# A change to a kernel

A Trainium2 kernel in Tile for eight cores. Each change is traced through the code before it is run; then its result is given, and at the end why.

## The inputs

From the reference program:

~~~python
D_MODEL = 1024
BATCH = 1
SEQ = 256
DEPTH = 2
HEAD_DIM = D_MODEL // 8
DILATED_CONFIGS = ((128, 1), (512, 4), (2048, 16))
N_GROUPS = len(DILATED_CONFIGS)
N_SLOT_HEADS = 4
N_ATTN_HEADS = N_GROUPS * N_SLOT_HEADS
QKV_WIDTH = 3 * N_ATTN_HEADS * HEAD_DIM
ATTN_WIDTH = N_SLOT_HEADS * HEAD_DIM
N_MEM = 256
N_MEM_HEADS = 4
MEM_WIDTH = N_MEM_HEADS * HEAD_DIM
N_FOURIER_GROUPS = 4
FOURIER_GROUP_DIM = HEAD_DIM
FOURIER_WIDTH = N_FOURIER_GROUPS * FOURIER_GROUP_DIM
MIX_WIDTH = ATTN_WIDTH + MEM_WIDTH
D_FF = ((8 * D_MODEL // 3 + 255) // 256) * 256
N_EXPERTS = 8
TOP_K = 2
D_FF_EXPERT = 7 * D_MODEL // 2
ALPHA = (2.0 * DEPTH) ** 0.25
BETA = (8.0 * DEPTH) ** -0.25
LN_EPS = 1e-5
NEG_INF = -1e30
N_EVEN = (DEPTH + 1) // 2
N_ODD = DEPTH // 2
kernel_name = "hybrid_dilated_fourier_memory_moe_encoder"
~~~

The reference program's inputs, by name, type and shape, before any split over the cores:

~~~text
x: bfloat16 [1, 256, 1024]
mem: bfloat16 [1, 256, 1024]
a_w_in: bfloat16 [1, 1024, 5120]
a_w_mem_kv: bfloat16 [1, 1024, 1024]
a_w_out: bfloat16 [1, 1024, 1024]
a_ln1_g: bfloat16 [1, 1024]
a_ln1_b: bfloat16 [1, 1024]
a_ffn_gate: bfloat16 [1, 1024, 2816]
a_ffn_up: bfloat16 [1, 1024, 2816]
a_ffn_down: bfloat16 [1, 2816, 1024]
a_ln2_g: bfloat16 [1, 1024]
a_ln2_b: bfloat16 [1, 1024]
b_w_in: bfloat16 [1, 1024, 1024]
b_fourier_g: bfloat16 [1, 4, 128]
b_w_mem_kv: bfloat16 [1, 1024, 1024]
b_w_out: bfloat16 [1, 1024, 1024]
b_ln1_g: bfloat16 [1, 1024]
b_ln1_b: bfloat16 [1, 1024]
b_router_w: bfloat16 [1, 1024, 8]
b_router_b: bfloat16 [1, 8]
b_moe_gate: bfloat16 [1, 8, 1024, 3584]
b_moe_up: bfloat16 [1, 8, 1024, 3584]
b_moe_down: bfloat16 [1, 8, 3584, 1024]
b_ln2_g: bfloat16 [1, 1024]
b_ln2_b: bfloat16 [1, 1024]
~~~

## The kernel

This version passes the check below. Parts that the changes do not touch are left out, as marked.

~~~python
import numpy as np
import concourse.bass as bass
from concourse import mybir
F32 = mybir.dt.float32
BF = mybir.dt.bfloat16
I32 = mybir.dt.int32
ALU = mybir.AluOpType
AF = mybir.ActivationFunctionType
AX = mybir.AxisListType
GROUPS = [list(range(8))]
ALL = ("core_a", "core_b", "hbm")
ALPHA = float(4.0 ** 0.25)
EPS = 1e-5
BIG = 1e34
def input_shard_spec():
    return {
        "a_ffn_gate": (None, None, ALL),
        "a_ffn_up": (None, None, ALL),
        "a_ffn_down": (None, ALL, None),
        "b_moe_gate": (None, ALL, None, None),
        "b_moe_up": (None, ALL, None, None),
        "b_moe_down": (None, ALL, None, None),
    }
def _bf16(a):
    import ml_dtypes
    return np.ascontiguousarray(a).astype(ml_dtypes.bfloat16)
def _constants():
    p = np.arange(128)
    ident = np.eye(128, dtype=np.float32)
# ... lines 30 to 71 left out
def kernel(tc, ins, outs):
# ... lines 73 to 76 left out
    cst_core_f = nc.inline_tensor(core_f_np, name="cst_core_f")
    V, A, P, S, G = nc.vector, nc.scalar, nc.tensor, nc.sync, nc.gpsimd
    pid = nc.partition_id()
    ismem = nc.snap((pid + 2) // 8, min_val=0, max_val=1)
    par = nc.snap(pid % 2, min_val=0, max_val=1)
    grp = nc.snap(pid % 4, min_val=0, max_val=3)
    half = nc.snap(pid // 4, min_val=0, max_val=1)
    from contextlib import ExitStack
    with ExitStack() as es:
        es.enter_context(tc.manual_schedule(engines={mybir.EngineType.SP, mybir.EngineType.Activation}))
        keep = es.enter_context(tc.sbuf_pool(name="keep", bufs=1))
        psp = es.enter_context(tc.psum_pool(name="psp", bufs=4))
        def pbig():
            return psp.tile([128, 512], F32, tag="big", name="pbig")
        def ph():
            return psp.tile([128, 512], F32, tag="h", name="ph")
        def phb():
            return psp.tile([128, 1024], BF, tag="h", name="phb")
        cmn = keep.tile([128, 1154], BF, name="cmn")
        cb = keep.tile([128, 1024], BF, name="cb")
        cf = keep.tile([128, 152], F32, name="cf")
# ... lines 98 to 102 left out
        BLK, XO = 24576, 6 * 24576 + 16384
        arena = es.enter_context(tc.sbuf_pool(name="arena", bufs=1))
        cur = {}
        def at(region, shape, dt, name):
            n = int(np.prod(shape[1:])) * (2 if dt == BF else 4)
            o = cur.get(region, region)
            cur[region] = o + (n + 31) // 32 * 32
            return arena.tile(shape, dt, name=name, offset=o)
        wg = [arena.tile([128, 8, 512], BF, name=f"wg{j}", offset=j * BLK) for j in range(4)]
        wu = [arena.tile([128, 8, 512], BF, name=f"wu{j}", offset=j * BLK + 8192) for j in range(4)]
        wd = [arena.tile([128, 4, 1024], BF, name=f"wd{j}", offset=j * BLK + 16384) for j in range(4)]
        R4, R5, R6, RX = 4 * BLK, 5 * BLK, 6 * BLK, XO + 8192
        gb = keep.tile([128, 72], F32, name="gb")
        ones = keep.tile([128, 128], F32, name="ones")
        V.memset(ones[:], 1.0 / 1024.0)
        zeros = keep.tile([128, 128], BF, name="zeros")
        V.memset(zeros[:], 0.0)
        epsc = keep.tile([128, 1], F32, name="epsc")
        V.memset(epsc[:], EPS)
        xres = keep.tile([128, 8, 32], F32, name="xres")
        k2T = keep.tile([128, 256], BF, name="k2T")
        v2 = keep.tile([128, 2, 128], BF, name="v2")
        w2in = at(XO, [128, 8, 256], BF, "w2in")
        w2out = at(XO, [128, 2, 1024], BF, "w2out")
        rw = keep.tile([128, 8, 8], BF, name="rw")
        rwf = keep.tile([128, 8, 8], F32, name="rwf")
        src = keep.tile([128, 8, 8, 32], BF, name="src")
        recv = keep.tile([128, 8, 256], BF, name="recv")
        every = keep.tile([128, 8, 256], BF, name="every")
        lgx = keep.tile([8, 8, 32], F32, name="lgx")
        lgs = keep.tile([8, 32], F32, name="lgs")
        pay = keep.tile([128, 256], BF, name="pay")
        zt = keep.tile([128, 8, 32], F32, name="zt")
        sq = keep.tile([128, 8, 32], F32, name="sq")
        st = keep.tile([128, 64], F32, name="st")
        ms = keep.tile([128, 64], F32, name="ms")
        tm = keep.tile([128, 64], F32, name="tm")
        queue = []
        def pump(n, after):
            for _ in range(min(n, len(queue))):
                for d in queue.pop(0)():
                    if after is not None:
                        tc.add_manual_dep(d.ins, after.ins.name, mybir.DependencyInfo(
                            mybir.DependencyClass.Sync, mybir.DependencyReason.DATA), reason="pace")
        def rsqrt(o, i):
            A.activation(out=o, in_=i, func=AF.Ln, bias=epsc[:, 0:1], scale=1.0)
            A.activation(out=o, in_=o, func=AF.Exp, scale=-0.5)
        def table(silu):
            A.preload_act_table_set("silu_and_others" if silu else "natural_log_exp_and_others")
        def a2a():
            with tc.collective(replica_groups=GROUPS, shared_outs=[recv[:]], sems=1) as cc:
                (sem,) = cc.sems
                inc = cc.remote_dma_broadcast_einops(
                    recv[:], src[:].rearrange("p s b t -> p s (b t)"), remote_sem=sem,
                    rearrange="R p S f -> S p R f")
                cc.wait_inc(sem, inc, acquire=[recv[:]])
        def ag(dst, s, pat="R p f -> S p R f"):
            with tc.collective(replica_groups=GROUPS, shared_outs=[dst], sems=1) as cc:
                (sem,) = cc.sems
                inc = cc.remote_dma_broadcast_einops(dst, s, remote_sem=sem, repeat=pat)
                cc.wait_inc(sem, inc, acquire=[dst])
        def agx(extra=False):
            dst = every[:].rearrange("p b (r t) -> p b r t", r=8)
            with tc.collective(replica_groups=GROUPS, shared_outs=[every[:], lgx[:]] if extra else [every[:]],
                               sems=2 if extra else 1) as cc:
                if extra:
                    inc2 = cc.remote_dma_broadcast_einops(lgx[:], lgs[:], remote_sem=cc.sems[1],
                                                          repeat="R p f -> S p R f")
                inc = cc.remote_dma_broadcast_einops(dst, pay[:, 0:256].rearrange("p (b t) -> p b t", b=8),
                                                     remote_sem=cc.sems[0], repeat="R p b t -> S p b R t")
                if extra:
                    cc.wait_inc(cc.sems[1], inc2, acquire=[lgx[:]])
                cc.wait_inc(cc.sems[0], inc, acquire=[every[:]])
        def layernorm(gi, bi, want_bf=True):
            ps = pbig()
            for r in range(8):
                P.matmul(ps[:, 0:256], lhsT=ident, rhs=recv[:, r, :], start=r == 0, stop=r == 7)
            zf = zt[:].rearrange("p b t -> p (b t)")
            V.scalar_tensor_tensor(out=zf, in0=xres[:].rearrange("p b t -> p (b t)"), scalar=ALPHA,
                                   in1=ps[:, 0:256], op0=ALU.mult, op1=ALU.add)
            A.activation(out=sq[:].rearrange("p b t -> p (b t)"), in_=zf, func=AF.Square)
            V.tensor_reduce(out=st[:, 0:32], in_=zt[:].rearrange("p b t -> p t b"), axis=AX.X, op=ALU.add)
            V.tensor_reduce(out=st[:, 32:64], in_=sq[:].rearrange("p b t -> p t b"), axis=AX.X, op=ALU.add)
            p2 = pbig()
            P.matmul(p2[:, 0:64], lhsT=ones[:], rhs=st[:], start=True, stop=True)
            V.tensor_copy(ms[:], p2[:, 0:64])
            V.tensor_tensor(out=tm[:, 0:32], in0=ms[:, 0:32], in1=ms[:, 0:32], op=ALU.mult)
            V.tensor_tensor(out=tm[:, 32:64], in0=ms[:, 32:64], in1=tm[:, 0:32], op=ALU.subtract)
            rsqrt(tm[:, 0:32], tm[:, 32:64])
            bc = lambda ap: ap.unsqueeze(1).to_broadcast([128, 8, 32])
            bg = lambda ap: ap.unsqueeze(2).to_broadcast([128, 8, 32])
            V.tensor_tensor(out=sq[:], in0=zt[:], in1=bc(ms[:, 0:32]), op=ALU.subtract)
            V.tensor_tensor(out=zt[:], in0=sq[:], in1=bc(tm[:, 0:32]), op=ALU.mult)
            V.tensor_tensor(out=sq[:], in0=zt[:], in1=bg(gb[:, gi * 8:gi * 8 + 8]), op=ALU.mult)
            last = None
            if want_bf:
                last = V.tensor_tensor(out=pay[:, 0:256].rearrange("p (b t) -> p b t", b=8), in0=sq[:],
                                in1=bg(gb[:, bi * 8:bi * 8 + 8]), op=ALU.add)
            V.tensor_tensor(out=xres[:], in0=sq[:], in1=bg(gb[:, bi * 8:bi * 8 + 8]), op=ALU.add)
            return last
        def final():
            fin = arena.tile([32, 1024], BF, name="fin", offset=2 * BLK)
            for j in range(2):
                pt = ph()
                for i in range(4):
                    b = 4 * j + i
                    P.transpose(pt[0:32, i * 128:(i + 1) * 128], xres[:, b, :], identf)
                if j == 0:
                    V.tensor_copy(fin[:, 0:512], pt[0:32, :])
                else:
                    A.activation(out=fin[:, 512:1024], in_=pt[0:32, :], func=AF.Copy)
            allf = arena.tile([32, 8, 1024], BF, name="allf", offset=BLK)
            ag(allf[:], fin[:])
            S.dma_start(out=outs[0][0].rearrange("(r p) d -> p r d", p=32), in_=allf[:])
        def evac_y(j, ps):
            o = src[:, :, 2 * j:2 * j + 2, :].rearrange("p s b t -> p b s t")
            i = ps[:].rearrange("p (b s t) -> p b s t", b=2, s=8)
            if j % 2 == 0:
                return V.tensor_copy(o, i)
            return A.activation(out=o, in_=i, func=AF.Copy)
        if True:
            xr = at(R4, [128, 2, 1024], BF, "xr")
            mr = at(R4, [128, 2, 1024], BF, "mr")
            wq = at(R4, [128, 8, 256], BF, "wq")
            wk = at(R4, [128, 8, 256], BF, "wk")
            wv = at(R4, [128, 8, 256], BF, "wv")
            wo = at(R5, [128, 2, 1024], BF, "wo")
            w2kv = at(R5, [128, 8, 256], BF, "w2kv")
            gr = at(R6, [72, 128], BF, "gr")
            V.memset(gr[:], 0.0)
            fg = at(R6, [128, 8, 352], BF, "fg")
            fu = at(R6, [128, 8, 352], BF, "fu")
            fd = at(RX, [128, 3, 1024], BF, "fd")
            table(False)
            win = ins["a_w_in"][0].rearrange("(c p) f -> p c f", p=128)
            wmk = ins["a_w_mem_kv"][0].rearrange("(c p) f -> p c f", p=128)
            S.dma_start(out=xr[:], in_=ins["x"][0].rearrange("(t p) d -> p t d", p=128))
            S.dma_start(out=cmn[:], in_=cst_common[:, :])
            S.dma_start(out=wq[:], in_=win[:, :, bass.ds(pid * 256 + ismem * 3072, 256)])
            S.dma_start(out=mr[:], in_=ins["mem"][0].rearrange("(t p) d -> p t d", p=128))
            S.dma_start(out=wk[:], in_=win[:, :, bass.ds(pid * 256 + 1536, 256)], cond=pid < 6,
                        bounds_check="skip_entire_dma")
            S.dma_start(out=wk[:], in_=wmk[:, :, bass.ds(par * 256, 256)], cond=pid >= 6,
                        bounds_check="skip_entire_dma")
            S.dma_start(out=cf[:], in_=cst_core_f[bass.ds(pid, 1), :, :].rearrange("o p f -> (o p) f"))
            S.dma_start(out=cb[:], in_=cst_core_b[bass.ds(pid, 1), :, :].rearrange("o p f -> (o p) f"))
            S.dma_start(out=wv[:], in_=win[:, :, bass.ds(pid * 256 + 3072, 256)], cond=pid < 6,
                        bounds_check="skip_entire_dma")
            S.dma_start(out=wv[:], in_=wmk[:, :, bass.ds(par * 256 + 512, 256)], cond=pid >= 6,
                        bounds_check="skip_entire_dma")
            S.dma_start(out=wo[:], in_=ins["a_w_out"][0, bass.ds(par * 256 + ismem * 512, 256), :].rearrange(
                "(c p) d -> p c d", p=128))
            mg = ins["b_moe_gate"][0, 0].rearrange("(c p) f -> p c f", p=128)
            mu = ins["b_moe_up"][0, 0].rearrange("(c p) f -> p c f", p=128)
            md = ins["b_moe_down"][0, 0].rearrange("(c p) d -> p c d", p=128)
            wkv = ins["b_w_mem_kv"][0].rearrange("(c p) f -> p c f", p=128)
            w2i = ins["b_w_in"][0].rearrange("(c p) f -> p c f", p=128)
            def dma(out, in_):
                return lambda: [S.dma_start(out=out, in_=in_)]
            def vectors():
                r = []
                for i, k in enumerate(("a_ln1_g", "a_ln1_b", "a_ln2_g", "a_ln2_b", "b_ln1_g", "b_ln1_b", "b_ln2_g",
                                       "b_ln2_b")):
                    r.append(S.dma_start(out=gr[i * 8:(i + 1) * 8, :], in_=ins[k][0].rearrange("(b p) -> b p", p=128)))
                r.append(S.dma_start(out=gr[64:65, 0:8], in_=ins["b_router_b"][:, :]))
                r.append(S.dma_start(out=gr[65:66, :], in_=ins["b_fourier_g"][0, bass.ds(grp, 1), :]))
                return r
            def pair(t, w, lo):
                return lambda: [S.dma_start(out=t[:, :, i * 128:(i + 1) * 128],
                                            in_=w[:, :, bass.ds(grp * 128 + i * 512, 128)]) for i in lo]
            def w2o():
                return [S.dma_start(out=w2out[:, i, :], in_=ins["b_w_out"][0, bass.ds(grp * 128 + i * 512, 128), :])
                        for i in range(2)]
            queue += [vectors,
                     dma(fg[:], ins["a_ffn_gate"][0].rearrange("(c p) f -> p c f", p=128)),
                     dma(fu[:], ins["a_ffn_up"][0].rearrange("(c p) f -> p c f", p=128)),
                     pair(w2kv, wkv, (0,)), pair(w2kv, wkv, (1,)),
                     dma(fd[:, 0:2, :], ins["a_ffn_down"][0, 0:256, :].rearrange("(c p) d -> p c d", p=128)),
                     dma(fd[0:96, 2, :], ins["a_ffn_down"][0, 256:352, :]),
                     pair(w2in, w2i, (0,)), pair(w2in, w2i, (1,)), w2o,
                     dma(rw[:], ins["b_router_w"][0].rearrange("(c p) e -> p c e", p=128))]
            def block(j):
                if j == 4:
                    for i in (4, 5, 6):
                        wg.append(arena.tile([128, 8, 512], BF, name=f"wg{i}", offset=i * BLK))
                        wu.append(arena.tile([128, 8, 512], BF, name=f"wu{i}", offset=i * BLK + 8192))
                        if i < 6:
                            wd.append(arena.tile([128, 4, 1024], BF, name=f"wd{i}", offset=i * BLK + 16384))
                q = [lambda: dma(wg[j][:], mg[:, :, j * 512:(j + 1) * 512])(),
                     lambda: dma(wu[j][:], mu[:, :, j * 512:(j + 1) * 512])()]
                if j < 6:
                    q.append(lambda: dma(wd[j][:], md[:, j * 4:(j + 1) * 4, :])())
                return q
            for j in range(4):
                queue += block(j)
            xmT = at(R5, [128, 2, 8, 256], BF, "xmT")
            for i, r in ((0, xr), (1, mr)):
                for t in range(2):
                    pt = phb()
                    for c in range(8):
                        P.transpose(pt[:, c * 128:(c + 1) * 128], r[:, t, c * 128:(c + 1) * 128], ident)
                    o = xmT[:, i, :, t * 128:(t + 1) * 128]
                    iv = pt[:].rearrange("p (c f) -> p c f", c=8)
                    if t == 0:
                        V.tensor_copy(o, iv)
                    else:
                        A.activation(out=o, in_=iv, func=AF.Copy)
            V.tensor_copy(xres[:], xmT[:, 0, :, bass.ds(pid * 32, 32)])
            qT = at(R5, [128, 2, 256], BF, "qT")
            kT = at(R5, [128, 2, 256], BF, "kT")
            vv = at(R5, [128, 2, 256], BF, "vv")
            pq = pbig()
            for h in range(2):
                for c in range(8):
                    P.matmul(pq[:, h * 256:(h + 1) * 256], lhsT=wq[:, c, h * 128:(h + 1) * 128],
                             rhs=xmT[:, 0, c, :], start=c == 0, stop=c == 7)
            A.activation(out=qT[:].rearrange("p h f -> p (h f)"), in_=pq[:], func=AF.Copy, scale=float(128 ** -0.5))
            pk = pbig()
            for h in range(2):
                for c in range(8):
                    P.matmul(pk[:, h * 256:(h + 1) * 256], lhsT=wk[:, c, h * 128:(h + 1) * 128],
                             rhs=xmT[:, bass.ds(ismem, 1), c, :].rearrange("p o f -> p (o f)"), start=c == 0, stop=c == 7)
            V.tensor_copy(kT[:].rearrange("p h f -> p (h f)"), pk[:])
            pv = pbig()
            for t in range(2):
                for c in range(8):
                    P.matmul(pv[:, t * 256:(t + 1) * 256],
                             lhsT=xmT[:, bass.ds(ismem, 1), c, t * 128:(t + 1) * 128].rearrange("p o f -> p (o f)"),
                             rhs=wv[:, c, :], start=c == 0, stop=c == 7)
            A.activation(out=vv[:].rearrange("p t f -> p (t f)"), in_=pv[:], func=AF.Copy)
            sc = at(R4, [128, 2, 2, 256], F32, "sc")
            pr = at(R5, [128, 2, 2, 256], BF, "pr")
            ml = at(R6, [128, 8], F32, "ml")
            nm = at(R6, [128, 4], F32, "nm")
            for t in range(2):
                s_ = pbig()
                for h in range(2):
                    P.matmul(s_[:, h * 256:(h + 1) * 256], lhsT=qT[:, h, t * 128:(t + 1) * 128], rhs=kT[:, h, :],
                             start=True, stop=True)
                for h in range(2):
                    V.scalar_tensor_tensor(out=sc[:, t, h, :], in0=cb[:, t * 256:(t + 1) * 256], scalar=cf[:, h:h + 1],
                                           in1=s_[:, h * 256:(h + 1) * 256], op0=ALU.mult, op1=ALU.add)
                V.tensor_reduce(out=ml[:, t * 2:t * 2 + 2], in_=sc[:, t, :, :], axis=AX.X, op=ALU.max)
                V.tensor_scalar(out=nm[:, t * 2:t * 2 + 2], in0=ml[:, t * 2:t * 2 + 2], scalar1=-1.0, scalar2=None,
                                op0=ALU.mult)
                for h in range(2):
                    k = t * 2 + h
                    last = A.activation(out=pr[:, t, h, :], in_=sc[:, t, h, :], func=AF.Exp, bias=nm[:, k:k + 1], scale=1.0,
                                 accum_out=ml[:, 4 + k:5 + k])
            mlx = at(R6, [128, 8, 8], F32, "mlx")
            pump(3, last)
            ag(mlx[:], ml[:])
            mm = at(R6, [128, 8, 4], F32, "mm")
            V.tensor_tensor(out=mm[:], in0=mlx[:, :, 0:4], in1=cf[:, 2:10].unsqueeze(2).to_broadcast([128, 8, 4]),
                            op=ALU.add)
            mx = at(R6, [128, 4], F32, "mx")
            V.tensor_reduce(out=mx[:], in_=mm[:].rearrange("p r k -> p k r"), axis=AX.X, op=ALU.max)
            ee = at(R6, [128, 9, 4], F32, "ee")
            V.tensor_tensor(out=ee[:, 0:8, :], in0=mm[:], in1=mx[:].unsqueeze(1).to_broadcast([128, 8, 4]),
                            op=ALU.subtract)
            V.tensor_tensor(out=ee[:, 8, :], in0=ml[:, 0:4], in1=mx[:], op=ALU.subtract)
            A.activation(out=ee[:].rearrange("p r k -> p (r k)"), in_=ee[:].rearrange("p r k -> p (r k)"), func=AF.Exp)
            V.tensor_tensor(out=mm[:], in0=ee[:, 0:8, :], in1=mlx[:, :, 4:8], op=ALU.mult)
            V.tensor_reduce(out=mx[:], in_=mm[:].rearrange("p r k -> p k r"), axis=AX.X, op=ALU.add)
            V.reciprocal(mx[:], mx[:])
            hw = at(R6, [128, 4], F32, "hw")
            V.tensor_tensor(out=hw[:], in0=ee[:, 8, :], in1=mx[:], op=ALU.mult)
            prT = at(R5, [128, 2, 2, 2, 128], BF, "prT")
            pt = phb()
            for t in range(2):
# ... lines 373 to 380 left out
                else:
                    A.activation(out=o, in_=iv, func=AF.Copy)
            po = ph()
            for t in range(2):
# ... lines 385 to 390 left out
            for k in range(4):
                if k % 2 == 0:
                    V.tensor_scalar(out=ob[:, k, :], in0=po[:, k * 128:(k + 1) * 128], scalar1=hw[:, k:k + 1],
                                    scalar2=None, op0=ALU.mult)
                else:
                    A.activation(out=ob[:, k, :], in_=po[:, k * 128:(k + 1) * 128], func=AF.Copy, scale=hw[:, k:k + 1])
            pt = phb()
            for t in range(2):
# ... lines 399 to 403 left out
            for j in range(4):
                py = pbig()
                for i in range(2):
                    for h in range(2):
                        b = 2 * j + i
                        P.matmul(py[:, i * 256:(i + 1) * 256], lhsT=wo[:, h, b * 128:(b + 1) * 128], rhs=oT[:, h, :],
                                 start=h == 0, stop=h == 1)
                last = evac_y(j, py)
            pump(4, last)
            a2a()
            pt = phb()
            P.transpose(pt[:, 0:72], gr[:], ident[0:72, 0:72])
            V.tensor_copy(gb[:], pt[:, 0:72])
            last = layernorm(0, 1)
            table(True)
            pump(7, last)
            agx()
            hs = at(RX, [128, 3, 256], F32, "hs")
            ha = at(RX, [128, 3, 256], BF, "ha")
            for f in range(3):
                m = 128 if f < 2 else 96
                pg = ph()
                for w, o in ((fg, 0), (fu, 256)):
                    for c in range(8):
                        P.matmul(pg[0:m, o:o + 256], lhsT=w[:, c, f * 128:f * 128 + m],
                                 rhs=every[:, c, :], start=c == 0, stop=c == 7)
                A.activation(out=hs[0:m, f, :], in_=pg[0:m, 0:256], func=AF.Silu)
                V.tensor_tensor(out=ha[0:m, f, :], in0=hs[0:m, f, :], in1=pg[0:m, 256:512], op=ALU.mult)
            for j in range(4):
                py = pbig()
                for i in range(2):
                    for f in range(3):
                        m = 128 if f < 2 else 96
                        b = 2 * j + i
                        P.matmul(py[:, i * 256:(i + 1) * 256], lhsT=fd[0:m, f, b * 128:(b + 1) * 128],
                                 rhs=ha[0:m, f, :], start=f == 0, stop=f == 2)
                last = evac_y(j, py)
            table(False)
            pump(2, last)
            a2a()
            pk = pbig()
            for c in range(8):
                P.matmul(pk[:, 0:256], lhsT=w2kv[:, c, 0:128], rhs=xmT[:, 1, c, :], start=c == 0, stop=c == 7)
            A.activation(out=k2T[:], in_=pk[:, 0:256], func=AF.Copy)
            pv = pbig()
            for t in range(2):
                for c in range(8):
                    P.matmul(pv[:, t * 128:(t + 1) * 128], lhsT=xmT[:, 1, c, t * 128:(t + 1) * 128],
                             rhs=w2kv[:, c, 128:256], start=c == 0, stop=c == 7)
            A.activation(out=v2[:].rearrange("p t f -> p (t f)"), in_=pv[:, 0:256], func=AF.Copy)
            V.tensor_copy(rwf[:], rw[:])
            last = layernorm(2, 3)
            pump(4, last)
            agx()
        cur[RX] = RX
        cur.pop(XO)
        if True:
            for j in (4, 5, 6):
                queue += block(j)
            pu = ph()
            for t in range(2):
                for c in range(8):
                    P.matmul(pu[:, t * 128:(t + 1) * 128], lhsT=every[:, c, t * 128:(t + 1) * 128],
                             rhs=w2in[:, c, 0:128], start=c == 0, stop=c == 7)
            pq = ph()
            for c in range(8):
                P.matmul(pq[:, 0:128], lhsT=w2in[:, c, 128:256],
                         rhs=every[:, c, bass.ds(half * 128, 128)], start=c == 0, stop=c == 7)
            un = at(RX, [128, 2, 128], BF, "un")
            for t in range(2):
                bs = at(RX, [128, 6], F32, f"bs{t}")
                mv = at(RX, [128, 2], F32, f"mv{t}")
                rs = at(RX, [128, 1], F32, f"rs{t}")
                V.bn_stats(out=bs[:], in_=pu[:, t * 128:(t + 1) * 128])
                V.bn_aggr(out=mv[:], in_=bs[:])
                rsqrt(rs[:], mv[:, 1:2])
                V.tensor_scalar(out=un[:, t, :], in0=pu[:, t * 128:(t + 1) * 128], scalar1=mv[:, 0:1],
                                scalar2=rs[:, 0:1], op0=ALU.subtract, op1=ALU.mult)
            q2T = at(RX, [128, 128], BF, "q2T")
            A.activation(out=q2T[:], in_=pq[:, 0:128], func=AF.Copy, scale=float(128 ** -0.5))
            ps2 = ph()
            P.matmul(ps2[:, 0:256], lhsT=q2T[:], rhs=k2T[:], start=True, stop=True)
            p1 = ph()
            for t in range(2):
                P.matmul(p1[:, 0:256], lhsT=un[:, t, :], rhs=cb[:, 512 + t * 256:512 + (t + 1) * 256],
                         start=t == 0, stop=t == 1)
            tt = at(RX, [128, 256], BF, "tt")
            A.activation(out=tt[:], in_=p1[:, 0:256], func=AF.Copy, scale=gb[:, 65:66])
            m2 = at(RX, [128, 1], F32, "m2")
            V.tensor_reduce(out=m2[:], in_=ps2[:, 0:256], axis=AX.X, op=ALU.max)
            V.tensor_scalar(out=m2[:], in0=m2[:], scalar1=-1.0, scalar2=None, op0=ALU.mult)
            p2e = at(RX, [128, 256], BF, "p2e")
            l2 = at(RX, [128, 1], F32, "l2")
            A.activation(out=p2e[:], in_=ps2[:, 0:256], func=AF.Exp, bias=m2[:, 0:1], scale=1.0, accum_out=l2[:, 0:1])
            V.reciprocal(l2[:], l2[:])
            p2n = at(RX, [128, 256], BF, "p2n")
            V.tensor_scalar(out=p2n[:], in0=p2e[:], scalar1=l2[:, 0:1], scalar2=None, op0=ALU.mult)
            pt = phb()
            for kc in range(2):
                P.transpose(pt[:, kc * 128:(kc + 1) * 128], p2n[:, kc * 128:(kc + 1) * 128], ident)
            p2T = at(RX, [128, 256], BF, "p2T")
            V.tensor_copy(p2T[:], pt[:, 0:256])
            pf = ph()
            P.matmul(pf[:, 0:128], lhsT=cd, rhs=tt[:, 0:128], start=True, stop=False)
            P.matmul(pf[:, 0:128], lhsT=nsd, rhs=tt[:, 128:256], start=False, stop=True)
            mixT = at(RX, [128, 2, 128], BF, "mixT")
            A.activation(out=mixT[:, 0, :], in_=pf[:, 0:128], func=AF.Copy)
            po = ph()
            for kc in range(2):
# ... lines 513 to 515 left out
            for j in range(2):
                py = pbig()
                for i in range(4):
                    b = 4 * j + i
                    for k in range(2):
                        P.matmul(py[:, i * 128:(i + 1) * 128], lhsT=w2out[:, k, b * 128:(b + 1) * 128],
                                 rhs=mixT[:, k, :], start=k == 0, stop=k == 1)
                o = src[:, bass.ds(half * 4, 4), 4 * j:4 * j + 4, :].rearrange("p s b t -> p b s t")
                iv = py[:].rearrange("p (b s t) -> p b s t", b=4, s=4)
                if j == 0:
                    V.tensor_copy(o, iv)
                else:
                    last = A.activation(out=o, in_=iv, func=AF.Copy)
            pump(3, last)
            a2a()
            last = layernorm(4, 5)
            pump(99, last)
            psm = ph()
            for b in range(8):
                P.matmul(psm[0:8, 32:64], lhsT=rwf[:, b, :], rhs=xres[:, b, :], start=b == 0, stop=b == 7)
            V.tensor_scalar(out=lgs[:], in0=psm[0:8, 32:64], scalar1=gb[0:8, 64:65],
                            scalar2=None, op0=ALU.add)
            agx(True)
            lgT = at(RX, [8, 256], F32, "lgT")
            V.tensor_copy(lgT[:].rearrange("p (r t) -> p r t", r=8), lgx[:])
            for t in range(2):
                P.transpose(psm[:, t * 8:(t + 1) * 8], lgT[:, t * 128:(t + 1) * 128], identf[0:8, 0:8])
            lg = at(RX, [128, 2, 8], F32, "lg")
            V.tensor_copy(lg[:].rearrange("p t e -> p (t e)"), psm[:, 0:16])
            x3 = src[:].rearrange("p s b t -> p (s b t)").rearrange("p (t f) -> p t f", t=2)
            for t in range(2):
                pt = psp.tile([128, 1024], BF, tag="big", name="pt")
                for b in range(8):
                    P.transpose(pt[:, b * 128:(b + 1) * 128], every[:, b, t * 128:(t + 1) * 128], ident)
                if t == 0:
                    A.activation(out=x3[:, t, :], in_=pt[:], func=AF.Copy)
                else:
                    V.tensor_copy(x3[:, t, :], pt[:])
# ... lines 554 to 557 left out
            V.tensor_tensor(out=el[:], in0=lg[:], in1=mx8[:, :, 0:1].to_broadcast([128, 2, 8]), op=ALU.subtract)
            A.activation(out=el[:].rearrange("p t e -> p (t e)"), in_=el[:].rearrange("p t e -> p (t e)"), func=AF.Exp)
            tk = at(RX, [128, 2, 8], F32, "tk")
            V.tensor_tensor(out=tk[:], in0=lg[:], in1=mx8[:, :, 1:2].to_broadcast([128, 2, 8]), op=ALU.is_ge)
            V.tensor_tensor(out=el[:], in0=el[:], in1=tk[:], op=ALU.mult)
            sm = at(RX, [128, 2], F32, "sm")
            V.tensor_reduce(out=sm[:], in_=el[:], axis=AX.X, op=ALU.add)
            V.reciprocal(sm[:], sm[:])
            ohb = cf[:, 10:18].unsqueeze(1).to_broadcast([128, 2, 8])
# ... lines 567 to 634 left out
            shaped = lambda ap: ap.shape_from_register(shp)
            def down(f):
                w = wd[f // 4][:, f % 4, :]
                for b in range(8):
                    P.matmul(shaped(yp[b // 2][:, (b % 2) * 256:(b % 2) * 256 + 256]),
                             lhsT=w[:, b * 128:(b + 1) * 128], rhs=shaped(act[(f // 2) % 3][:, f % 2, :]),
                             start=f == 0 and b % 2 == 0, stop=f == 27, skip_group_check=True)
            for it in range(14):
# ... lines 643 to 651 left out
                if it == 2:
                    wd.append(arena.tile([128, 4, 1024], BF, name="wd6", offset=0))
# ... lines 654 to 688 left out
~~~

## The check

Each version is built for the chip and then run in the instruction-level simulator with its race detector on. The run must end, and the outputs must be finite and agree with the reference within bounds. A version can fail by a data race, a semaphore race, a deadlock, NaN or inf, wrong values, a read of memory that it has not written, or a refusal by the build. The simulator fills memory that was never written with NaN and refuses most reads of bytes that still belong to an earlier tile. Tile gives a tile its slot at its first write; tiles of one tag take their slots in the order in which the code first writes them, while other ready work may be reordered; a deadlock over slots is found when the kernel is built.

## Change 1, to the kernel above

~~~diff
--- before.py
+++ after.py
@@ -173,16 +173,18 @@
                 if extra:
                     cc.wait_inc(cc.sems[1], inc2, acquire=[lgx[:]])
                 cc.wait_inc(cc.sems[0], inc, acquire=[every[:]])
-        def layernorm(gi, bi, want_bf=True):
+        def layernorm(gi, bi, want_bf=True, n=(0, 0)):
             ps = pbig()
             for r in range(8):
                 P.matmul(ps[:, 0:256], lhsT=ident, rhs=recv[:, r, :], start=r == 0, stop=r == 7)
             zf = zt[:].rearrange("p b t -> p (b t)")
-            V.scalar_tensor_tensor(out=zf, in0=xres[:].rearrange("p b t -> p (b t)"), scalar=ALPHA,
+            z = V.scalar_tensor_tensor(out=zf, in0=xres[:].rearrange("p b t -> p (b t)"), scalar=ALPHA,
                                    in1=ps[:, 0:256], op0=ALU.mult, op1=ALU.add)
+            pump(n[0], z)
             A.activation(out=sq[:].rearrange("p b t -> p (b t)"), in_=zf, func=AF.Square)
             V.tensor_reduce(out=st[:, 0:32], in_=zt[:].rearrange("p b t -> p t b"), axis=AX.X, op=ALU.add)
-            V.tensor_reduce(out=st[:, 32:64], in_=sq[:].rearrange("p b t -> p t b"), axis=AX.X, op=ALU.add)
+            z = V.tensor_reduce(out=st[:, 32:64], in_=sq[:].rearrange("p b t -> p t b"), axis=AX.X, op=ALU.add)
+            pump(n[1], z)
             p2 = pbig()
             P.matmul(p2[:, 0:64], lhsT=ones[:], rhs=st[:], start=True, stop=True)
             V.tensor_copy(ms[:], p2[:, 0:64])
@@ -240,18 +242,17 @@
             S.dma_start(out=cmn[:], in_=cst_common[:, :])
             S.dma_start(out=wq[:], in_=win[:, :, bass.ds(pid * 256 + ismem * 3072, 256)])
             S.dma_start(out=mr[:], in_=ins["mem"][0].rearrange("(t p) d -> p t d", p=128))
-            S.dma_start(out=wk[:], in_=win[:, :, bass.ds(pid * 256 + 1536, 256)], cond=pid < 6,
-                        bounds_check="skip_entire_dma")
-            S.dma_start(out=wk[:], in_=wmk[:, :, bass.ds(par * 256, 256)], cond=pid >= 6,
-                        bounds_check="skip_entire_dma")
-            S.dma_start(out=cf[:], in_=cst_core_f[bass.ds(pid, 1), :, :].rearrange("o p f -> (o p) f"))
+            def either(t, a, b, between):
+                i1 = S.dma_start(out=t, in_=a, cond=pid < 6, bounds_check="skip_entire_dma")
+                between()
+                i2 = S.dma_start(out=t, in_=b, cond=pid >= 6, bounds_check="skip_entire_dma")
+                tc.declare_no_dep(i2.ins, i1.ins, reason="only one of the two runs")
+            either(wk[:], win[:, :, bass.ds(pid * 256 + 1536, 256)], wmk[:, :, bass.ds(par * 256, 256)],
+                   lambda: S.dma_start(out=cf[:], in_=cst_core_f[bass.ds(pid, 1), :, :].rearrange("o p f -> (o p) f")))
             S.dma_start(out=cb[:], in_=cst_core_b[bass.ds(pid, 1), :, :].rearrange("o p f -> (o p) f"))
-            S.dma_start(out=wv[:], in_=win[:, :, bass.ds(pid * 256 + 3072, 256)], cond=pid < 6,
-                        bounds_check="skip_entire_dma")
-            S.dma_start(out=wv[:], in_=wmk[:, :, bass.ds(par * 256 + 512, 256)], cond=pid >= 6,
-                        bounds_check="skip_entire_dma")
-            S.dma_start(out=wo[:], in_=ins["a_w_out"][0, bass.ds(par * 256 + ismem * 512, 256), :].rearrange(
-                "(c p) d -> p c d", p=128))
+            either(wv[:], win[:, :, bass.ds(pid * 256 + 3072, 256)], wmk[:, :, bass.ds(par * 256 + 512, 256)],
+                   lambda: S.dma_start(out=wo[:], in_=ins["a_w_out"][0, bass.ds(par * 256 + ismem * 512, 256), :].rearrange(
+                       "(c p) d -> p c d", p=128)))
             mg = ins["b_moe_gate"][0, 0].rearrange("(c p) f -> p c f", p=128)
             mu = ins["b_moe_up"][0, 0].rearrange("(c p) f -> p c f", p=128)
             md = ins["b_moe_down"][0, 0].rearrange("(c p) d -> p c d", p=128)
@@ -259,28 +260,27 @@
             w2i = ins["b_w_in"][0].rearrange("(c p) f -> p c f", p=128)
             def dma(out, in_):
                 return lambda: [S.dma_start(out=out, in_=in_)]
-            def vectors():
-                r = []
-                for i, k in enumerate(("a_ln1_g", "a_ln1_b", "a_ln2_g", "a_ln2_b", "b_ln1_g", "b_ln1_b", "b_ln2_g",
-                                       "b_ln2_b")):
-                    r.append(S.dma_start(out=gr[i * 8:(i + 1) * 8, :], in_=ins[k][0].rearrange("(b p) -> b p", p=128)))
-                r.append(S.dma_start(out=gr[64:65, 0:8], in_=ins["b_router_b"][:, :]))
-                r.append(S.dma_start(out=gr[65:66, :], in_=ins["b_fourier_g"][0, bass.ds(grp, 1), :]))
-                return r
+            for i, k in enumerate(("a_ln1_g", "a_ln1_b", "a_ln2_g", "a_ln2_b", "b_ln1_g", "b_ln1_b", "b_ln2_g",
+                                   "b_ln2_b")):
+                S.dma_start(out=gr[i * 8:(i + 1) * 8, :], in_=ins[k][0].rearrange("(b p) -> b p", p=128))
+            S.dma_start(out=gr[64:65, 0:8], in_=ins["b_router_b"][:, :])
+            S.dma_start(out=gr[65:66, :], in_=ins["b_fourier_g"][0, bass.ds(grp, 1), :])
             def pair(t, w, lo):
                 return lambda: [S.dma_start(out=t[:, :, i * 128:(i + 1) * 128],
                                             in_=w[:, :, bass.ds(grp * 128 + i * 512, 128)]) for i in lo]
             def w2o():
                 return [S.dma_start(out=w2out[:, i, :], in_=ins["b_w_out"][0, bass.ds(grp * 128 + i * 512, 128), :])
                         for i in range(2)]
-            queue += [vectors,
-                     dma(fg[:], ins["a_ffn_gate"][0].rearrange("(c p) f -> p c f", p=128)),
-                     dma(fu[:], ins["a_ffn_up"][0].rearrange("(c p) f -> p c f", p=128)),
-                     pair(w2kv, wkv, (0,)), pair(w2kv, wkv, (1,)),
-                     dma(fd[:, 0:2, :], ins["a_ffn_down"][0, 0:256, :].rearrange("(c p) d -> p c d", p=128)),
-                     dma(fd[0:96, 2, :], ins["a_ffn_down"][0, 256:352, :]),
-                     pair(w2in, w2i, (0,)), pair(w2in, w2i, (1,)), w2o,
-                     dma(rw[:], ins["b_router_w"][0].rearrange("(c p) e -> p c e", p=128))]
+            def halves(t, w):
+                return [dma(t[:, c:c + 4, :], w[:, c:c + 4, :]) for c in (0, 4)]
+            fgv = ins["a_ffn_gate"][0].rearrange("(c p) f -> p c f", p=128)
+            fuv = ins["a_ffn_up"][0].rearrange("(c p) f -> p c f", p=128)
+            queue += halves(fg, fgv) + halves(fu, fuv) + [
+                dma(fd[:, 0:2, :], ins["a_ffn_down"][0, 0:256, :].rearrange("(c p) d -> p c d", p=128)),
+                dma(fd[0:96, 2, :], ins["a_ffn_down"][0, 256:352, :]),
+                pair(w2kv, wkv, (0,)), pair(w2kv, wkv, (1,)),
+                pair(w2in, w2i, (0,)), pair(w2in, w2i, (1,)), w2o,
+                dma(rw[:], ins["b_router_w"][0].rearrange("(c p) e -> p c e", p=128))]
             def block(j):
                 if j == 4:
                     for i in (4, 5, 6):
@@ -288,10 +288,13 @@
                         wu.append(arena.tile([128, 8, 512], BF, name=f"wu{i}", offset=i * BLK + 8192))
                         if i < 6:
                             wd.append(arena.tile([128, 4, 1024], BF, name=f"wd{i}", offset=i * BLK + 16384))
-                q = [lambda: dma(wg[j][:], mg[:, :, j * 512:(j + 1) * 512])(),
-                     lambda: dma(wu[j][:], mu[:, :, j * 512:(j + 1) * 512])()]
+                q = []
+                for t, w in ((wg, mg), (wu, mu)):
+                    for c in (0, 4):
+                        q.append(lambda t=t, w=w, c=c: dma(t[j][:, c:c + 4, :], w[:, c:c + 4, j * 512:(j + 1) * 512])())
                 if j < 6:
-                    q.append(lambda: dma(wd[j][:], md[:, j * 4:(j + 1) * 4, :])())
+                    for i in (0, 2):
+                        q.append(lambda i=i: dma(wd[j][:, i:i + 2, :], md[:, j * 4 + i:j * 4 + i + 2, :])())
                 return q
             for j in range(4):
                 queue += block(j)
@@ -350,7 +353,7 @@
                     last = A.activation(out=pr[:, t, h, :], in_=sc[:, t, h, :], func=AF.Exp, bias=nm[:, k:k + 1], scale=1.0,
                                  accum_out=ml[:, 4 + k:5 + k])
             mlx = at(R6, [128, 8, 8], F32, "mlx")
-            pump(3, last)
+            pump(2, last)
             ag(mlx[:], ml[:])
             mm = at(R6, [128, 8, 4], F32, "mm")
             V.tensor_tensor(out=mm[:], in0=mlx[:, :, 0:4], in1=cf[:, 2:10].unsqueeze(2).to_broadcast([128, 8, 4]),
@@ -366,7 +369,8 @@
             V.tensor_reduce(out=mx[:], in_=mm[:].rearrange("p r k -> p k r"), axis=AX.X, op=ALU.add)
             V.reciprocal(mx[:], mx[:])
             hw = at(R6, [128, 4], F32, "hw")
-            V.tensor_tensor(out=hw[:], in0=ee[:, 8, :], in1=mx[:], op=ALU.mult)
+            last = V.tensor_tensor(out=hw[:], in0=ee[:, 8, :], in1=mx[:], op=ALU.mult)
+            pump(2, last)
             prT = at(R5, [128, 2, 2, 2, 128], BF, "prT")
             pt = phb()
             for t in range(2):
@@ -409,14 +413,14 @@
                         P.matmul(py[:, i * 256:(i + 1) * 256], lhsT=wo[:, h, b * 128:(b + 1) * 128], rhs=oT[:, h, :],
                                  start=h == 0, stop=h == 1)
                 last = evac_y(j, py)
-            pump(4, last)
+            pump(2, last)
             a2a()
             pt = phb()
             P.transpose(pt[:, 0:72], gr[:], ident[0:72, 0:72])
             V.tensor_copy(gb[:], pt[:, 0:72])
-            last = layernorm(0, 1)
+            last = layernorm(0, 1, n=(2, 1))
             table(True)
-            pump(7, last)
+            pump(3, last)
             agx()
             hs = at(RX, [128, 3, 256], F32, "hs")
             ha = at(RX, [128, 3, 256], BF, "ha")
@@ -427,7 +431,8 @@
                     for c in range(8):
                         P.matmul(pg[0:m, o:o + 256], lhsT=w[:, c, f * 128:f * 128 + m],
                                  rhs=every[:, c, :], start=c == 0, stop=c == 7)
-                A.activation(out=hs[0:m, f, :], in_=pg[0:m, 0:256], func=AF.Silu)
+                last = A.activation(out=hs[0:m, f, :], in_=pg[0:m, 0:256], func=AF.Silu)
+                pump(2, last)
                 V.tensor_tensor(out=ha[0:m, f, :], in0=hs[0:m, f, :], in1=pg[0:m, 256:512], op=ALU.mult)
             for j in range(4):
                 py = pbig()
@@ -452,8 +457,8 @@
                              rhs=w2kv[:, c, 128:256], start=c == 0, stop=c == 7)
             A.activation(out=v2[:].rearrange("p t f -> p (t f)"), in_=pv[:, 0:256], func=AF.Copy)
             V.tensor_copy(rwf[:], rw[:])
-            last = layernorm(2, 3)
-            pump(4, last)
+            last = layernorm(2, 3, n=(2, 1))
+            pump(2, last)
             agx()
         cur[RX] = RX
         cur.pop(XO)
@@ -477,7 +482,7 @@
                 V.bn_stats(out=bs[:], in_=pu[:, t * 128:(t + 1) * 128])
                 V.bn_aggr(out=mv[:], in_=bs[:])
                 rsqrt(rs[:], mv[:, 1:2])
-                V.tensor_scalar(out=un[:, t, :], in0=pu[:, t * 128:(t + 1) * 128], scalar1=mv[:, 0:1],
+                last = V.tensor_scalar(out=un[:, t, :], in0=pu[:, t * 128:(t + 1) * 128], scalar1=mv[:, 0:1],
                                 scalar2=rs[:, 0:1], op0=ALU.subtract, op1=ALU.mult)
             q2T = at(RX, [128, 128], BF, "q2T")
             A.activation(out=q2T[:], in_=pq[:, 0:128], func=AF.Copy, scale=float(128 ** -0.5))
@@ -488,7 +493,9 @@
                 P.matmul(p1[:, 0:256], lhsT=un[:, t, :], rhs=cb[:, 512 + t * 256:512 + (t + 1) * 256],
                          start=t == 0, stop=t == 1)
             tt = at(RX, [128, 256], BF, "tt")
-            A.activation(out=tt[:], in_=p1[:, 0:256], func=AF.Copy, scale=gb[:, 65:66])
+            pump(2, last)
+            last = A.activation(out=tt[:], in_=p1[:, 0:256], func=AF.Copy, scale=gb[:, 65:66])
+            pump(1, last)
             m2 = at(RX, [128, 1], F32, "m2")
             V.tensor_reduce(out=m2[:], in_=ps2[:, 0:256], axis=AX.X, op=ALU.max)
             V.tensor_scalar(out=m2[:], in0=m2[:], scalar1=-1.0, scalar2=None, op0=ALU.mult)
@@ -497,10 +504,11 @@
             A.activation(out=p2e[:], in_=ps2[:, 0:256], func=AF.Exp, bias=m2[:, 0:1], scale=1.0, accum_out=l2[:, 0:1])
             V.reciprocal(l2[:], l2[:])
             p2n = at(RX, [128, 256], BF, "p2n")
-            V.tensor_scalar(out=p2n[:], in0=p2e[:], scalar1=l2[:, 0:1], scalar2=None, op0=ALU.mult)
+            last = V.tensor_scalar(out=p2n[:], in0=p2e[:], scalar1=l2[:, 0:1], scalar2=None, op0=ALU.mult)
             pt = phb()
             for kc in range(2):
                 P.transpose(pt[:, kc * 128:(kc + 1) * 128], p2n[:, kc * 128:(kc + 1) * 128], ident)
+            pump(1, last)
             p2T = at(RX, [128, 256], BF, "p2T")
             V.tensor_copy(p2T[:], pt[:, 0:256])
             pf = ph()
@@ -526,15 +534,15 @@
                     V.tensor_copy(o, iv)
                 else:
                     last = A.activation(out=o, in_=iv, func=AF.Copy)
-            pump(3, last)
+            pump(2, last)
             a2a()
-            last = layernorm(4, 5)
-            pump(99, last)
+            layernorm(4, 5, n=(2, 2))
             psm = ph()
             for b in range(8):
                 P.matmul(psm[0:8, 32:64], lhsT=rwf[:, b, :], rhs=xres[:, b, :], start=b == 0, stop=b == 7)
-            V.tensor_scalar(out=lgs[:], in0=psm[0:8, 32:64], scalar1=gb[0:8, 64:65],
+            last = V.tensor_scalar(out=lgs[:], in0=psm[0:8, 32:64], scalar1=gb[0:8, 64:65],
                             scalar2=None, op0=ALU.add)
+            pump(99, last)
             agx(True)
             lgT = at(RX, [8, 256], F32, "lgT")
             V.tensor_copy(lgT[:].rearrange("p (r t) -> p r t", r=8), lgx[:])
~~~

### Trace

**Step 1. The hunks in order.**
- `layernorm` takes `n=(0, 0)`. It pumps `n[0]` queue items after `z` (writer of `zt`) and `n[1]` after the second reduce into `st`.
- `either` issues the two conditional loads of `wk`, and of `wv`, with `cf` or `wo` between them, and calls `tc.declare_no_dep(i2.ins, i1.ins, ...)`.
- The ten `gr` loads leave the queue and are issued at once on SP.
- The queue splits `fg` and `fu` in halves and puts `fd` before `w2kv`.
- `block` splits `wg`, `wu` and `wd` in halves.
- Pump counts change: 2 before `ag(mlx)`, 2 after `hw`, 2 before the first `a2a`, `n=(2, 1)` then 3, 2 per FFN trip, `n=(2, 1)` then 2, then 2, 1, 1, 2, `n=(2, 2)`, 99.
- `pump(99)` moves behind the write of `lgs`.

**Step 2. Queue contents by hand.**
- `halves(fg)` gives 2 items, `halves(fu)` 2, `fd` 2, `w2kv` 2, `w2in` 2, `w2o` 1, `rw` 1. That is 12.
- Blocks 0 to 3 give 4 + 2 = 6 each, so 24.
- Blocks 4 and 5 add 6 each and block 6 adds 4, so 16 later.

**Step 3. Is every weight queued before its first reader in the code?**
- `pump(2)` before `ag(mlx)`: both `fg` halves. After `hw`: both `fu` halves. Before `a2a`: both `fd` items.
- `layernorm(0, 1, n=(2, 1))`: both `w2kv` halves, then `w2in` for i = 0. `pump(3)`: `w2in` for i = 1, `w2out`, `rw`. All 12 are out.
- The FFN reads `fg`, `fu` and `fd` after that point. `w2kv` is read after the second `a2a`, `rw` by `V.tensor_copy(rwf[:], rw[:])`, and `w2in` and `w2out` later still.

Each read is traced after its write, so each has a writer on record.

**Step 4. The expert blocks.**
- FFN trips f = 0, 1, 2 take 6 items: all of block 0.
- `pump(2)` takes `wg1`. `layernorm(2, 3)` takes both `wu1` halves and the first `wd1` half. `pump(2)` takes the second `wd1` half and the first `wg2` half.
- 5 + 6 items remain. Blocks 4 to 6 make it 27.
- The Fourier part takes 2 + 1 + 1 + 2 = 6 and `layernorm(4, 5)` takes 4, leaving 17. `pump(99)` takes one item of block 3 and the 16 of blocks 4 to 6.

Does any block load land on live bytes? Blocks 0 to 3 occupy 0 to 98304, below `R4` = 98304. Blocks 4 to 6 overlay R4, R5 and R6 up to `wu6`'s end, 147456 + 16384 = 163840 = `XO`. They are first written only in `pump(99)`, after the printed readers of `xmT`, `w2kv`, `fg` and `fu`. Tile's releases depend on all accessors of the old tiles, which orders those writes behind the readers.

**Step 5. Lambdas and shapes.** `lambda t=t, w=w, c=c:` binds the loop values, and `i=i` does too. `j` is the argument of its own `block` call, so it does not drift. `t[j]` is looked up when run, after `block(4)` has appended indices 4, 5 and 6. The slices agree: `t[j][:, c:c + 4, :]` is [128, 4, 512] on both sides; `wd[j][:, i:i + 2, :]` takes `md` rows j*4+i to j*4+i+2, so j = 3, i = 2 gives 14 to 16. `fg` halves are [128, 4, 352]. `dma(...)()` returns a list, as `pump` iterates.

**Step 6. `gr` issued early.** `V.memset(gr[:], 0.0)` stands before the ten loads, and the loads cover rows 0 to 63, row 64 columns 0 to 7, and row 65. The memset supplies the rest, so `P.transpose(pt[:, 0:72], gr[:], ...)` reads only written rows. The loads overlap the memset's bytes, which gives a tracked write-after-write edge. `gr` lies at R6, bytes 147456 to 147712, with nothing before it there. It closes.

**Step 7. Can the new pacing edges form a cycle on SP?** Each edge runs from an instruction already traced to a later DMA. `z` in `layernorm` depends on `recv`, filled by an `a2a` traced earlier. The Silu edge points at an ACT instruction already issued in order. `lgs` depends on `psm`, `rwf`, `xres` and `gb`, all earlier, and its DMAs precede `agx(True)` in the code. No edge points forward, so there is no loop.

**Step 8. `last` at each pump.** After `hw`, `last` is the V multiply; in the Fourier part it is the t = 1 `un` write, then `tt`, then `p2n`; at j = 1 it is reassigned before `pump(2, last)`. `layernorm(4, 5)` discards its return, and `last` is then the `lgs` write. All are instructions, none is None.

**Step 9. `either`.** The conditions are `pid < 6` and `pid >= 6`, so on every core exactly one load moves bytes. The write-to-write edge is therefore not needed by itself. The old edge also carried something: a reader that waited on `i2` knew `i1` had landed. On cores 0 to 5 the real transfer is `i1` and `i2` is skipped. Does the matmul reading `wk[:, c, ...]` still wait on `i1`? DMA completion is not FIFO per issuing engine, the Trainium skill's DMA page says, so SP order does not supply it. If the history drops `i1` once `i2` covers the same tile, the reader waits on the skipped load alone and races. If the history keeps both writers, the matmul waits on both. The call names only the pair `i2`, `i1` and removes no edge from a reader to `i1`. Tile records dependencies from access history and its waits on DMAs are not reduced through other processors, which favours a direct wait. The printed lines do not settle it further.

**Step 10. Other operands.** `cf` and `wo` between the pair touch other tiles, and `cf` still precedes its first use in `sc`. No new PSUM tile or engine operand appears; `pu`, `p1` and `psm` keep their readers and engines.

**Step 11. Weighing.** Pump counts, overlays, closures and edges all close. The riskiest access is the matmul's read of `wk` (and `wv`) on cores 0 to 5 after `declare_no_dep`. It is closed by the declaration covering only `i2.ins, i1.ins`, leaving each reader's own dependency on the tile's writers. A data race there is the one remaining way to fail; the forecast is a pass.

Verdict before the run: it passes the check (chance of passing: 68 in 100).

### Result

The version failed with a data race.

~~~text
concourse.bass_interp.WorkerRaceCondition: Worker process crashed during simulation: 1 (exit code 1), 2 (exit code 1), 3 (exit code 1), 4 (exit code 1), 5 (exit code 1), 6 (exit code 1)
Worker 1 raised bass_rust.RaceCondition: Single-core race (core 0)
READ(wk_229) without proper synchronization with prior op WRITE(wk_229) that updates DMAHW4_88 to 16, but this READ only waited on DMAHW4_88 >= 0. The prior op is SDMA packets on HWDGE queue of SP (qSPDynamicHW) engines 0,1,2,3,4,5,6,7,8,9,10,11,12,13,14,15 (#4 on engine 0).
Prior Instruction I-243 :  SP DMACopy out=[dt.bfloat16@wk_229_set:[[2048, 128], [256, 8], [1, 256]], R64[SP_bcreg0_lo:SP_bcreg0_hi]] in=[dt.bfloat16@a_w_in_set:R[SP_tmp_3038][[5120, 128], [655360, 8], [1, 256]], R64[SP_bcreg0_lo:SP_bcreg0_hi]] queue=qSPDynamicHW mode=Copy oob_is_err=False cce_op=AluOpType.bypass single_packet=False ant_dge_precooked=True  update:S[DMAHW4_88]+=16 layer=timed_kernel
Current Instruction I-2014 :  PE Ldweights wait:S[DMAHW6_88]>=16 in=[dt.bfloat16@wk_229_set:[[2048, 128], [1, 128]]] tile_size=(128, 128) tile_position=(0, 0)  layer=timed_kernel
Prior Instruction Traceback:
File "kernel.py", line 250, in kernel
either(wk[:], win[:, :, bass.ds(pid * 256 + 1536, 256)], wmk[:, :, bass.ds(par * 256, 256)],
File "kernel.py", line 246, in either
i1 = S.dma_start(out=t, in_=a, cond=pid < 6, bounds_check="skip_entire_dma")
Current Instruction Traceback:
File "kernel.py", line 326, in kernel
P.matmul(pk[:, h * 256:(h + 1) * 256], lhsT=wk[:, c, h * 128:(h + 1) * 128],
~~~

## Trying a fix

Step 9's dropped-writer case happened: PE's `Ldweights` of `wk` waits for `DMAHW6_88` >= 16, while I-243, `i1` in `either`, updates `DMAHW4_88`. Without the pair's edge nothing orders `i1` before the reader. Deleting `tc.declare_no_dep` restores that chain for `wk` and likewise `wv`.

~~~diff
--- before.py
+++ after.py
@@ -247,5 +247,4 @@
                 between()
                 i2 = S.dma_start(out=t, in_=b, cond=pid >= 6, bounds_check="skip_entire_dma")
-                tc.declare_no_dep(i2.ins, i1.ins, reason="only one of the two runs")
             either(wk[:], win[:, :, bass.ds(pid * 256 + 1536, 256)], wmk[:, :, bass.ds(par * 256, 256)],
                    lambda: S.dma_start(out=cf[:], in_=cst_core_f[bass.ds(pid, 1), :, :].rearrange("o p f -> (o p) f")))
~~~

With the edge back, `i2` is issued only after `i1` has reached its full count, so a reader that waits for `i2` also follows `i1`, whichever load is skipped. The `cf` and `wo` loads stay between the pairs, and the halves and pacing stay. No tile or byte is added. The remaining risk is a fault in the moved pumps that this early race hid; steps 4 and 7 speak against one. Chance of passing: 88 in 100.

The patched version passed the check.

The run confirms that the check passes once the pair's order is back; no chip ran it. The patch cures the race with more order than needed: `i2` again waits for `i1`, so the independence of the two loads is given up, though `cf` or `wo` still stands between them. A direct wait on `i1` at each reader would have kept it. The one deletion also restores the order for `wv`, which has the same shape but is not named in the message.

## Why change 1 failed

Where two writes go through the same whole-tile slice, as `i1` and `i2` do here, a later reader's wait goes to the last of them; the message and the code together bear this out. Before the change, the second load's wait for the first made that one wait enough, even where the second load was skipped. A chip would be harmed too: the Trainium skill's DMA page says completion is not FIFO per issuing engine, so the matmul can load stale weights.

The trace in hindsight. Step 9 reached the right place and named the mechanism: "If the history drops `i1` once `i2` covers the same tile, the reader waits on the skipped load alone and races." It then took the other branch, reasoning that the call "names only the pair `i2`, `i1` and removes no edge from a reader to `i1`". That assumed such an edge existed. The printed code shows that `i1` and `i2` both write the whole tile, so with the pair ordered an edge from reader to `i1` would be redundant, and no line of the diff added one. That waits on DMAs are not reduced through other processors concerns known dependencies, not which writers the history keeps.

Step 11 repeats the error where it calls the read "closed by the declaration covering only `i2.ins, i1.ins`". Step 4's count of 11 before the added blocks, 27 after, and 17 left for `pump(99)` recounts correctly. The patched version keeps those counts and passed, and no second fault showed.

To carry over. When a declared independence removes the order between two covering writes of one tile, find for each reader a wait that orders it after the earlier write, either its own or one through another instruction that it follows. Without one, count the earlier write as unordered, above all where the later one may be skipped.
